# A change to a kernel

A Trainium2 kernel in raw Bass. Each change is traced through the code before it is run; then its result is given, and at the end why.

## The inputs

From the reference program:

~~~python
D_MODEL = 1024
BATCH = 1
SEQ = 512
DEPTH = 2
CHUNK = 64
EPS = 1e-6
D_RNN = 1536
RNN_BLOCKS = 16
BLOCK_W = D_RNN // RNN_BLOCKS
CONV_WIDTH = 4
LRU_C = 8.0
HEAD_DIM = 64
N_Q_HEADS = D_MODEL // HEAD_DIM
N_KV_HEADS = 2
GROUP = N_Q_HEADS // N_KV_HEADS
WINDOW = 128
WINDOW_CHUNKS = WINDOW // CHUNK
KEYS_PER_BLOCK = WINDOW_CHUNKS * CHUNK
NEG_INF = -1e30
D_FF = ((8 * D_MODEL // 3 + 255) // 256) * 256
kernel_name = "yoco_rglru_swa_sink_alibi_sandwich"
_drawn_inputs = setup_inputs
def setup_inputs(seed: int = 0) -> dict:
    key = jax.random.key(seed)
    ks = jax.random.split(key, 24)
    n_a = DEPTH // 2
    n_b = DEPTH - n_a
    f32 = jnp.float32
    nrm = lambda k, shape, fan: jax.random.normal(k, shape, f32) * fan ** -0.5
    gain = lambda k, shape: 1.0 + 0.05 * jax.random.normal(k, shape, f32)
    a0 = jax.random.uniform(ks[9], (n_a, D_RNN), f32, 0.9, 0.999)
    sig = a0 ** (1.0 / LRU_C)
    return {
        "x": jax.random.normal(ks[0], (BATCH, SEQ, D_MODEL), f32),
        "a_w_in": nrm(ks[1], (n_a, D_MODEL, 2 * D_RNN), D_MODEL),
        "a_conv_w": nrm(ks[2], (n_a, CONV_WIDTH, D_RNN), CONV_WIDTH),
        "a_conv_b": 0.01 * jax.random.normal(ks[3], (n_a, D_RNN), f32),
        "a_w_rg": nrm(ks[4], (n_a, RNN_BLOCKS, BLOCK_W, BLOCK_W), BLOCK_W),
        "a_b_rg": 0.01 * jax.random.normal(ks[5], (n_a, RNN_BLOCKS, BLOCK_W), f32),
        "a_w_ig": nrm(ks[6], (n_a, RNN_BLOCKS, BLOCK_W, BLOCK_W), BLOCK_W),
        "a_b_ig": 0.01 * jax.random.normal(ks[7], (n_a, RNN_BLOCKS, BLOCK_W), f32),
        "a_lam": jnp.log(sig / (1.0 - sig)),
        "a_w_out": nrm(ks[8], (n_a, D_RNN, D_MODEL), D_RNN),
        "kv_norm": gain(ks[10], (D_MODEL,)),
        "w_kv": nrm(ks[11], (D_MODEL, 2 * N_KV_HEADS * HEAD_DIM), D_MODEL),
        "b_w_q": nrm(ks[12], (n_b, D_MODEL, N_Q_HEADS * HEAD_DIM), D_MODEL),
        "b_sinks": jax.random.normal(ks[13], (n_b, N_Q_HEADS), f32),
        "b_w_o": nrm(ks[14], (n_b, N_Q_HEADS * HEAD_DIM, D_MODEL), N_Q_HEADS * HEAD_DIM),
        "ffn_w_gu": nrm(ks[15], (DEPTH, D_MODEL, 2 * D_FF), D_MODEL),
        "ffn_w_down": nrm(ks[16], (DEPTH, D_FF, D_MODEL), D_FF),
        "mix_pre": gain(ks[17], (DEPTH, D_MODEL)),
        "mix_post": gain(ks[18], (DEPTH, D_MODEL)),
        "ffn_pre": gain(ks[19], (DEPTH, D_MODEL)),
        "ffn_post": gain(ks[20], (DEPTH, D_MODEL)),
    }
def setup_inputs(seed=0):
    import zlib
    import numpy as np
    out = dict(_drawn_inputs(seed))
    spreads = {}
    factors = {'a_b_rg': 23.658, 'a_b_ig': 8.0}
    for name, (base, spread) in spreads.items():
        noise = np.random.default_rng([zlib.crc32(name.encode()), seed]).standard_normal(out[name].shape)
        drawn = base * np.exp(spread * noise) if base else spread * noise
        out[name] = __import__('jax').numpy.asarray(drawn.astype(out[name].dtype))
    for name, factor in factors.items():
        out[name] = (out[name] * factor).astype(out[name].dtype)
    return out
~~~

## The kernel

This version passes the check below. Parts that the changes do not touch are left out, as marked.

~~~python
import concourse.bass as bass
from concourse import mybir
from contextlib import ExitStack
F32 = mybir.dt.float32
F32R = mybir.dt.float32r
I32 = mybir.dt.int32
ALU = mybir.AluOpType
ACT = mybir.ActivationFunctionType
AX = mybir.AxisListType
P = 128
D, S, R, FF = 1024, 512, 1536, 2816
DC, RC, FC = D // P, R // P, FF // P
TC = S // P
BW = 96
HD, HEADS, CHUNK = 64, 16, 64
EPS = 1e-6
MASKED = 1e33
W_COLS = 1024
CREDIT = 8
T_IN = 0
T_OUT = T_IN + 32
T_GU = [T_OUT + 16, 0]
T_DN = [T_GU[0] + 44, 0]
T_KV = T_DN[0] + 32
T_Q = T_KV + 4
T_O = T_Q + 8
T_GU[1] = T_O + 8
T_DN[1] = T_GU[1] + 44
DN_K = [6, 5, 6, 5]
DN_AT = [0, 6, 11, 17]
RI_AT = [0, 256, 640 - 128]
RI_PAIRS = [[0, 1], [0, 1, 2], [1, 2]]
RI_COLS = 896
IN_RAW = [0, 1, 2, 3, None, None, 0, 1]
PREP = {"mix": 0, "ffn0": 1, "kv": 2, "q": 3, "ffn1": 4}
SQS = {"mix": 0, "ffn0": 1, "kv": 2, "ffn1": 3}
RES = {"ffn0": 0, "kv": 1, "ffn1": 2, "out": 3}
BLOCK_NORM = {"post_mix0": 0, "post_ffn0": 1, "post_mix1": 2, "post_ffn1": 3}
NORM = {"mix": 0, "post_mix0": 1, "ffn0": 2, "post_ffn0": 3, "kv": 4, "post_mix1": 5, "ffn1": 6, "post_ffn1": 7}
# ... lines 40 to 45 stand in the diff
    def inc(self, ins):
        ins.then_inc(self.sem, 1)
        self.n += 1
        return self.n + self.shift
def repeat(eng, times, count, per_turn, body):
    if times <= 0:
        return
    start = count.n
    with eng.Fori(0, times) as i:
        count.shift = i * per_turn
        body(i)
        assert count.n - start == per_turn, (count.n - start, per_turn)
    count.n, count.shift = start + times * per_turn, 0
def trunk(nc, x, a_w_in, a_conv_w, a_conv_b, a_w_rg, a_b_rg, a_w_ig, a_b_ig, a_lam, a_w_out,
# ... lines 60 to 62 left out
    def sb(name, shape, dt=F32, offset=None):
        n = 4
        for d in shape[1:]:
            n *= d
        if offset is None:
            offset = at["top"]
            at["top"] += (n + 31) // 32 * 32
        at[name] = offset
        return nc.alloc_sbuf_tensor_at(name, shape, dt, offset=offset)
# ... lines 72 to 89 left out
    dist = sb("dist", [P, 3 * CHUNK])
    slopes = sb("slopes", [P, HEADS])
    sinks_in = sb("sinks_in", [P, HEADS])
    sinks = sb("sinks", [P, DC, TC, 2])
    rstd = sb("rstd", [P, S])
# ... lines 95 to 101 left out
    xp = sb("xp", [P, S + 4])
    xc = sb("xc", [P, 3, S])
    xc_hi = sb("xc_hi", [P, 3, S], F32R)
    xc_lo = sb("xc_lo", [P, 3, S], F32R)
    gate = sb("gate", [P, 3, S])
    t_i = sb("t_i", [P, 3, S])
    t_u = sb("t_u", [P, 3, S])
    root = scratch[:, 0:3, :]
    decay = sb("decay", [P, S])
    state = scratch[:, 3, :]
    end_a = at["top"]
    at["top"] = U
    hid_hi = sb("hid_hi", [P, FC, S], F32R)
    hid_lo = sb("hid_lo", [P, FC, S], F32R)
    end_f = at["top"]
    at["top"] = U
    o_hi = sb("o_hi", [P, DC, S], F32R)
# ... lines 119 to 127 stand in the diff
    v_hi = sb("v_hi", [P, TC, P], F32R)
    v_lo = sb("v_lo", [P, TC, P], F32R)
    va_hi = sb("va_hi", [P, TC, P], F32R)
    va_lo = sb("va_lo", [P, TC, P], F32R)
    s_sb = sb("s_sb", [P, 2, TC, 2, 3 * CHUNK])
    p_hi = sb("p_hi", [P, 2, 4 * P], F32R)
    p_lo = sb("p_lo", [P, 2, 4 * P], F32R)
    sm = sb("sm", [P, 2, 6, 2 * TC])
    end_b = at["top"]
    o_tok = sb("o_tok", [P, DC, S], F32, U)
# ... lines 138 to 144 left out
    o_v = b_w_o[0].rearrange("(g c d) n -> g d c n", g=2, d=HD)
# ... lines 146 to 148 left out
    with ExitStack() as ctx:
        banks = [ctx.enter_context(nc.psum_tensor(f"bank{b}", [P, S], F32)) for b in range(6)]
        o_ps = ctx.enter_context(nc.psum_tensor("o_ps", [P, TC, 2, P], F32))
        stat = o_ps[:, 2:4, :, :].rearrange("p j g n -> p (j g n)")
        def sem(name):
            return ctx.enter_context(nc.semaphore(name))
        x_landed = [sem(f"x_landed{c}") for c in range(TC)]
# ... lines 156 to 168 left out
        tiles_done = sem("tiles_done")
# ... lines 170 to 197 left out
        hidlo_ready = sem("hidlo_ready")
        mix_free = sem("mix_free")
        sum_ready = sem("sum_ready")
        dve_steps = sem("dve_steps")
        kv_read = sem("kv_read")
        khi_ready = sem("khi_ready")
# ... lines 204 to 217 stand in the diff
        o_ready = sem("o_ready")
        ohi_ready = sem("ohi_ready")
        olo_ready = sem("olo_ready")
        ot_ready = sem("ot_ready")
        otok_ready = sem("otok_ready")
        block = ctx.enter_context(nc.Block())
        @block.sync
        def _(sp):
            uses = [0, 0, 0, 0]
            def load(t, slot, lag, src, cols, part=(0, P)):
                sp.lower_ap_dma(src)
                sp.wait_ge(w_lo_ready, CREDIT + t - lag + 1)
                dst = raw[part[0]:part[1], slot, 0:cols]
                return sp.dma_start(dst.rearrange("p (k n) -> p k n", n=P), src)
            for c in range(TC):
# ... lines 233 to 240 left out
            sp.dma_start(sinks_in[:, :], b_sinks[0:1, :].broadcast_to([P, HEADS])).then_inc(params_landed, 16)
            sp.wait_ge(zero_ready, 1)
            def group(g):
                t = T_IN + 8 * g
                lags = [2, 2, 6, 8 - 0, None, None, 6, 6]
                for p in range(8):
                    if IN_RAW[p] is None:
# ... lines 248 to 250 left out
                        sp.wait_ge(w_lo_ready, CREDIT + t + p - 8 + 1)
                        for (b, r0, n, k, p0), src in zip(ri_parts, blocks):
                            lo = RI_AT[k] + BW * b
                            sp.dma_start(ri_raw[p0:p0 + n, p - 4, lo:lo + BW], src).then_inc(ri_landed[p - 4], 16)
                    else:
                        half, m = (1, 3 * g + p) if p < 3 else (0, 3 * g + (0, 0, 0, 0, 0, 0, 1, 2)[p])
                        src = win_v[:, :, half, bass.ds(m, 1), :].rearrange("p k o c -> p k (o c)")
                        load(t + p, IN_RAW[p], lags[p], src, W_COLS).then_inc(raw_landed[IN_RAW[p]], 16)
            with sp.Fori(0, 4) as g:
                group(g)
            with sp.Fori(0, 4) as i:
                for s in range(4):
                    m, half = 2 * i + s // 2, s % 2
                    load(T_OUT + 4 * i + s, s, 2 if s < 2 else 4, wout_v[:, 6 * half:6 * half + 6, bass.ds(P * m, P)],
                         6 * P).then_inc(raw_landed[s], 16)
            def ffn(f):
                with sp.Fori(0, FC // 2) as i:
                    for s in range(4):
                        m, up = 2 * i + s // 2, s % 2
                        load(T_GU[f] + 4 * i + s, s, 4, gu_v[f][:, :, up, bass.ds(P * m, P)],
                             W_COLS).then_inc(raw_landed[s], 16)
# ... lines 272 to 278 left out
            with sp.Fori(0, 2) as i:
                for s in range(4):
# ... lines 281 to 283 left out
                    sp.wait_ge(w_lo_ready, CREDIT + T_Q + m - 4 + 1)
# ... lines 285 to 287 left out
            with sp.Fori(0, 2) as i:
                for s in range(4):
# ... lines 290 to 292 left out
                    sp.wait_ge(w_lo_ready, CREDIT + T_O + m - 4 + 1)
# ... lines 294 to 303 left out
        def _(pool):
            steps = Count(pool_steps)
            def then(ins):
                pool.wait_ge(pool_steps, steps.inc(ins))
# ... lines 308 to 319 left out
        def _(act):
            steps = Count(act_steps)
            landed = [0, 0, 0, 0]
            def split_hi(t, slot, raw_slot, count, cols):
                act.wait_ge(raw_landed[raw_slot], 16 * count)
                act.wait_ge(tiles_done, CREDIT + t - 4 + 1)
                nc.scalar.copy(w_hi[:, slot, 0:cols], raw[:, raw_slot, 0:cols]).then_inc(w_hi_ready, 1)
            def split_ri(t, g, slot, which):
                act.wait_ge(ri_landed[which], 96 * (g + 1))
                act.wait_ge(tiles_done, CREDIT + t - 4 + 1)
                nc.scalar.copy(w_hi[:, slot, 0:RI_COLS], ri_raw[:, which, :]).then_inc(w_hi_ready, 1)
            def prep(k, stage, gain_col, dst_hi, squares=True):
                nc.scalar.mul(dst_hi[:, k, :], h[:, k, :], gains[:, gain_col + k:gain_col + k + 1]).then_inc(xhi_ready, 1)
# ... lines 333 to 337 left out
            def root_of_mean(norm):
# ... lines 339 to 342 left out
                nc.scalar.activation(std, stat, ACT.Sqrt, bias=eps[:, 0:1], scale=1.0 / D).then_inc(std_ready, 1)
            act.sem_inc(ri_free, 3)
            act.sem_inc(mix_free, 2)
            act.wait_ge(lam_abs, 1)
            nc.scalar.activation(sp_t[:, 1, :], sp_t[:, 0, :], ACT.Exp, scale=-1.0).then_inc(lam_exp, 1)
            act.wait_ge(params_ready, 1)
            for k in range(DC):
                act.wait_ge(xt_ready, k + 1)
                nc.scalar.copy(h[:, k, :], banks[4 + k % 2][:, :]).then_inc(h_copied, 1)
                act.wait_ge(h_copied, k + 1)
                nc.scalar.mul(x_hi[:, k, :], h[:, k, :], gains[:, G_MIX_PRE + k:G_MIX_PRE + k + 1]).then_inc(xhi_ready, 1)
# ... lines 354 to 360 left out
            def group(g, last=False):
# ... lines 362 to 373 left out
                for p in range(3):
# ... lines 375 to 377 left out
                    nc.scalar.activation(xc[:, p, :], xp[:, 1:S + 1], ACT.Identity, bias=rnn[:, bass.ds(R_CONV_B + c, 1)],
                                         scale=rnn[:, bass.ds(R_CONV_W + c, 1)]).then_inc(tap_ready, 1)
                    act.wait_ge(conv_ready, c + 1)
                    nc.scalar.copy(xc_hi[:, p, :], xc[:, p, :]).then_inc(xchi_ready, 1)
# ... lines 382 to 387 left out
                act.wait_ge(tiles_done, CREDIT + t + 4 + 1)
                for j in range(3):
                    ins = nc.scalar.activation(t_u[:, j, :], banks[3 + j][:, :], ACT.Tanh,
                                               bias=half_b[:, bass.ds(3 * g + j, 1)], scale=0.5)
                    ins.then_inc(ri_free, 1)
                ahead(5)
                act.wait_ge(tiles_done, CREDIT + t + 5 + 1)
                for j in range(3):
                    nc.scalar.activation(t_i[:, j, :], banks[3 + j][:, :], ACT.Tanh,
                                         bias=half_b[:, bass.ds(RC + 3 * g + j, 1)], scale=0.5).then_inc(ri_free, 1)
# ... lines 398 to 418 left out
            def out_chunk(stage, m, par, gain_col, t):
                n = DC * OUTS[stage] + m
                act.wait_ge(tiles_done, CREDIT + t + 1)
# ... lines 422 to 437 left out
            base = [8 + 4, 8 + 4, 4 + 4, 4 + 4]
# ... lines 439 to 445 left out
            def ffn(f, base):
                residual(f"ffn{f}", f"post_mix{f}", G_FFN_PRE + DC * f, x_hi)
                root_of_mean(f"ffn{f}")
                def pairs(i, last=False):
                    for a in range(2):
                        n = FC * f + 2 * i + a
                        for s in (2 * a, 2 * a + 1):
                            slot = (s + 3) % 4
# ... lines 454 to 462 left out
                b2 = [n + FC // 2 for n in base]
                def down(m, par, last=False):
                    for s in range(4):
                        slot = (s + 3) % 4
                        cols = DN_K[slot] * P
                        if last and s > 0:
                            cols = 4 * P if f == 0 else 0
                        if cols:
                            split_hi(T_DN[f] + 4 * m + s + 3, slot, slot, b2[slot] + m + (2 if s > 0 else 1), cols)
                    out_chunk(f"ffn{f}", m, par, G_FFN_POST + DC * f, T_DN[f] + 4 * m + 3)
                def two(i, last=False):
                    down(2 * i, 0)
                    down(2 * i + 1, 1, last)
                repeat(act, DC // 2 - 1, steps, 0, two)
                two(DC // 2 - 1, last=True)
                return [n + DC for n in b2]
            base = ffn(0, base)
# ... lines 480 to 488 stand in the diff
            act.wait_ge(kv_read, 1)
            nc.scalar.copy(k_hi[:, :], kv[:, 0, :]).then_inc(khi_ready, 1)
            act.wait_ge(v_turned, 1)
# ... lines 492 to 555 stand in the diff
                act.wait_ge(ot_ready, k + 1)
                nc.scalar.copy(o_tok[:, k, :], banks[4 + k % 2][:, :]).then_inc(otok_ready, 1)
        @block.vector
        def _(dve):
            v = nc.vector
            steps = Count(dve_steps)
            def then(ins):
                dve.wait_ge(dve_steps, steps.inc(ins))
            def split_lo(t, slot, raw_slot, cols):
                dve.wait_ge(w_hi_ready, t + 1)
                v.tensor_tensor(w_lo[:, slot, 0:cols], raw[:, raw_slot, 0:cols], w_hi[:, slot, 0:cols].bitcast(F32),
                                ALU.subtract).then_inc(w_lo_ready, 1)
            def split_lo_ri(t, slot, which):
                dve.wait_ge(w_hi_ready, t + 1)
                v.tensor_tensor(w_lo[:, slot, 0:RI_COLS], ri_raw[:, which, :], w_hi[:, slot, 0:RI_COLS].bitcast(F32),
                                ALU.subtract).then_inc(w_lo_ready, 1)
            def input_lo(k, stage, gain_col, hi, lo):
                dve.wait_ge(xhi_ready, DC * PREP[stage] + k + 1)
                v.scalar_tensor_tensor(out=lo[:, k, :], in0=h[:, k, :], scalar=gains[:, gain_col + k:gain_col + k + 1],
                                       in1=hi[:, k, :].bitcast(F32), op0=ALU.mult, op1=ALU.subtract).then_inc(x_ready, 1)
            def reciprocal_of_root(norm):
                dve.wait_ge(std_ready, NORM[norm] + 1)
                v.reciprocal(rstd[:, :], std).then_inc(rstd_ready, 1)
                dve.wait_ge(rstd_ready, NORM[norm] + 1)
# ... lines 580 to 587 stand in the diff
            then(v.tensor_copy(rnn[:, :], banks[1][:, 0:R_ROWS]))
            lam = rnn[:, R_LAM:R_LAM + RC]
            v.tensor_scalar(half_b[:, :], rnn[:, R_BRG:R_BRG + 2 * RC], 0.5, None, ALU.mult)
            v.tensor_scalar(sp_t[:, 3, :], lam, -1.0, 0.0, ALU.mult, ALU.max)
            then(v.tensor_scalar(sp_t[:, 2, :], lam, -1.0, None, ALU.mult))
            v.tensor_tensor(sp_t[:, 0, :], sp_t[:, 2, :], lam, ALU.max).then_inc(lam_abs, 1)
            dve.wait_ge(lam_exp, 1)
            then(v.tensor_scalar(sp_t[:, 0, :], sp_t[:, 1, :], 2.0, None, ALU.add))
            then(v.reciprocal(sp_t[:, 0, :], sp_t[:, 0, :]))
            then(v.tensor_tensor(sp_t[:, 1, :], sp_t[:, 1, :], sp_t[:, 0, :], ALU.mult))
            then(v.tensor_tensor(sp_t[:, 2, :], sp_t[:, 1, :], sp_t[:, 1, :], ALU.mult))
            then(v.tensor_scalar(sp_t[:, 0, :], sp_t[:, 2, :], 1.0 / 15, 1.0 / 13, ALU.mult, ALU.add))
            for n in (11, 9, 7, 5, 3, 1):
                then(v.tensor_tensor(sp_t[:, 0, :], sp_t[:, 0, :], sp_t[:, 2, :], ALU.mult))
                then(v.tensor_scalar(sp_t[:, 0, :], sp_t[:, 0, :], 1.0 / n, None, ALU.add))
            then(v.tensor_tensor(sp_t[:, 0, :], sp_t[:, 0, :], sp_t[:, 1, :], ALU.mult))
            then(v.tensor_scalar(sp_t[:, 0, :], sp_t[:, 0, :], 2.0, None, ALU.mult))
            then(v.tensor_tensor(sp_t[:, 0, :], sp_t[:, 0, :], sp_t[:, 3, :], ALU.add))
# ... lines 606 to 614 left out
            v.memset(dist[CHUNK:P, 0:CHUNK], MASKED).then_inc(params_ready, 1)
# ... lines 616 to 622 left out
            def group(g, last=False):
# ... lines 624 to 636 left out
                for j in range(3):
                    c = 3 * g + j
                    dve.wait_ge(tiles_done, CREDIT + t + j + 1)
                    v.tensor_tensor(xp[:, 4:S + 4], banks[j][:, :], rstd[:, :], ALU.mult).then_inc(xp_ready, 1)
                    ahead(j)
                    dve.wait_ge(tap_ready, c + 1)
                    for k in range(1, 4):
                        ins = v.scalar_tensor_tensor(out=xc[:, j, :], in0=xp[:, 1 + k:S + 1 + k],
# ... lines 645 to 651 left out
                def gate_in(j):
                    dve.wait_ge(tiles_done, CREDIT + t + (3, 6, 7)[j] + 1)
                    v.tensor_tensor(gate[:, j, :], banks[j][:, :], rstd[:, :], ALU.mult).then_inc(gate_ready, 1)
                def recurrence(j):
# ... lines 656 to 665 left out
                    v.tensor_tensor(gate[:, j, :], state, gate[:, j, :], ALU.mult).then_inc(y_ready, 1)
                def y_low(j):
                    c = 3 * g + j
                    dve.wait_ge(yhi_ready, c + 1)
                    v.tensor_tensor(y_lo[:, bass.ds(c, 1), :].rearrange("p o n -> p (o n)"), gate[:, j, :],
                                    y_hi[:, bass.ds(c, 1), :].rearrange("p o n -> p (o n)").bitcast(F32),
                                    ALU.subtract).then_inc(ylo_ready, 1)
# ... lines 673 to 689 left out
            def sum_squares(stage, m):
                n = DC * OUTS[stage] + m
                dve.wait_ge(mix_free, 2 + n + 1)
                v.tensor_tensor(sq_sum, sq_sum, sq[:, 0, :], ALU.add).then_inc(sum_ready, 1)
# ... lines 694 to 703 left out
            def residual(stage, norm, gain_col=None, hi=None, lo=None):
                reciprocal_of_root(norm)
                for k in range(DC):
                    then(v.tensor_tensor(mix[:, k, :], mix[:, k, :], rstd[:, :], ALU.mult))
                    v.tensor_tensor(h[:, k, :], h[:, k, :], mix[:, k, :], ALU.add).then_inc(h_ready, 1)
# ... lines 709 to 712 left out
            def ffn(f):
                residual(f"ffn{f}", f"post_mix{f}", G_FFN_PRE + DC * f, x_hi, x_lo)
                reciprocal_of_root(f"ffn{f}")
                def pairs(i, last=False):
                    for a in range(2):
                        n = FC * f + 2 * i + a
                        for s in (2 * a, 2 * a + 1):
                            slot = (s + 3) % 4
                            split_lo(T_GU[f] + 4 * i + s + 3, slot, slot, DN_K[slot] * P if last and s > 0 else W_COLS)
                        dve.wait_ge(tiles_done, CREDIT + T_GU[f] + 4 * i + 2 * a + 1 + 1)
                        v.tensor_tensor(scratch[:, a, :], banks[2 * a][:, :], rstd[:, :], ALU.mult).then_inc(g_ready, 1)
# ... lines 724 to 731 left out
                        v.tensor_tensor(hid_lo[:, at_m, :].rearrange("p o n -> p (o n)"), scratch[:, 2 + a, :],
                                        hid_hi[:, at_m, :].rearrange("p o n -> p (o n)").bitcast(F32),
                                        ALU.subtract).then_inc(hidlo_ready, 1)
                repeat(dve, FC // 2 - 1, steps, 0, pairs)
# ... lines 736 to 738 left out
                def down(m, last=False):
                    for s in range(4):
                        slot = (s + 3) % 4
                        cols = DN_K[slot] * P
                        if last and s > 0:
                            cols = 4 * P if f == 0 else 0
                        if cols:
                            split_lo(T_DN[f] + 4 * m + s + 3, slot, slot, cols)
                    sum_squares(f"ffn{f}", m)
                repeat(dve, DC - 1, steps, 0, down)
                down(DC - 1, last=True)
            ffn(0)
# ... lines 751 to 758 stand in the diff
            v.tensor_tensor(kv[:, 1, :], banks[1][:, :], rstd[:, :], ALU.mult)
            v.tensor_tensor(kv[:, 0, :], banks[0][:, :], rstd[:, :], ALU.mult).then_inc(kv_read, 1)
            dve.wait_ge(khi_ready, 1)
            v.tensor_tensor(k_lo[:, :], kv[:, 0, :], k_hi[:, :].bitcast(F32), ALU.subtract)
            dve.wait_ge(vhi_ready, 2)
            v.tensor_tensor(v_lo[:, :, :], banks[3][:, :].rearrange("p (j n) -> p j n", n=P), v_hi[:, :, :].bitcast(F32),
                            ALU.subtract)
            v.tensor_tensor(va_lo[0:HD, 1:TC, :], banks[2][0:HD, P:S].rearrange("p (j n) -> p j n", n=P),
# ... lines 767 to 851 stand in the diff
        def _(pe):
            def products(ps, hi_w, lo_w, hi_x, lo_x, first, final):
                nc.tensor.matmul(ps, hi_w, hi_x, start=first, stop=False)
                nc.tensor.matmul(ps, hi_w, lo_x, start=False, stop=False)
                return nc.tensor.matmul(ps, lo_w, hi_x, start=False, stop=final)
            def tile(ps, slot, at, k, first, final, hi=x_hi, lo=x_lo):
                cols = slice(at * P, at * P + P)
                return products(ps, w_hi[:, slot, cols], w_lo[:, slot, cols], hi[:, k, :], lo[:, k, :], first, final)
            def tile_ready(t):
                pe.wait_ge(w_lo_ready, CREDIT + t + 1)
# ... lines 862 to 865 left out
            pe.sem_inc(tiles_done, CREDIT)
# ... lines 867 to 879 left out
            def block_gates(g):
                for which in range(2):
# ... lines 882 to 885 left out
                    for m in range(3):
                        pe.wait_ge(ri_free, 6 * g + 3 * which + m + 1)
                        ks = RI_PAIRS[m]
# ... lines 889 to 893 left out
                    ins.then_inc(tiles_done, 1)
            def t_slot(p):
                return p % 4
            def xg_tile(g, p, n, bank):
# ... lines 898 to 904 left out
                ins.then_inc(tiles_done, 1)
# ... lines 906 to 912 left out
            for k in range(DC):
# ... lines 914 to 916 left out
                for p in range(3):
# ... lines 918 to 920 left out
                    if k == DC - 1:
                        ins.then_inc(tiles_done, 1)
# ... lines 923 to 930 left out
            def w_out(i, first=False):
                for s in range(4):
# ... lines 933 to 941 left out
                    ins.then_inc(tiles_done, 1)
# ... lines 943 to 948 left out
            def ffn(f):
                sum_block(f"post_mix{f}", f"mix{f}")
                def pair(n, a, first=False):
# ... lines 952 to 954 left out
                    for k in range(DC):
                        if first:
                            pe.wait_ge(x_ready, DC * PREP[f"ffn{f}"] + k + 1)
                        for u in range(2):
                            ins = tile(banks[2 * a + u][:, :], 2 * a + u, k, k, k == 0, k == DC - 1)
                            if k == DC - 1:
                                ins.then_inc(tiles_done, 1)
# ... lines 962 to 968 left out
                def down(m, par, first=False):
                    pe.wait_ge(mix_free, DC * OUTS[f"ffn{f}"] + m + 1)
                    for s in range(4):
# ... lines 972 to 977 left out
                        ins.then_inc(tiles_done, 1)
# ... lines 979 to 985 left out
            for k in range(DC):
                pe.wait_ge(x_ready, DC * PREP["kv"] + k + 1)
                for u in range(2):
                    s = 2 * (k // 4) + u
                    if k % 4 == 0:
                        tile_ready(T_KV + s)
                    ins = tile(banks[u][:, :], s, k % 4, k, k == 0, k == DC - 1, xkv_hi, xkv_lo)
                    if k % 4 == 3:
                        ins.then_inc(tiles_done, 1)
                sum_chunk("kv", k)
            pe.wait_ge(kv_read, 1)
            for j in range(TC):
                ins = nc.tensor.transpose(banks[3][:, j * P:(j + 1) * P], kv[:, 1, j * P:(j + 1) * P], ident[:, :])
# ... lines 999 to 1036 stand in the diff
                    for g in range(2):
# ... lines 1038 to 1074 stand in the diff
                for k in range(DC):
                    ins = tile(banks[4 + s % 2][:, :], s, k, k, k == 0, k == DC - 1, o_hi, o_lo)
                ins.then_inc(tiles_done, 1)
            with pe.Fori(0, 2) as i:
                for s in range(4):
                    w_o(4 * i + s, s)
            ffn(1)
            sum_block("post_ffn1", "ffn1")
            for k in range(DC):
# ... lines 1084 to 1086 left out
                for c in range(TC):
# ... lines 1088 to 1106 left out
~~~

## The check

Each version is built for the chip and then run in the instruction-level simulator with its race detector on. The run must end, and the outputs must be finite and agree with the reference within bounds. A version can fail by a data race, a semaphore race, a deadlock, NaN or inf, wrong values, a read of memory that it has not written, or a refusal by the build. The simulator fills memory that was never written with NaN and refuses most reads of bytes that still belong to an earlier tile.

## Change 1, to the kernel above

~~~diff
--- before.py
+++ after.py
@@ -40,6 +40,13 @@
 OUTS = {"mix0": 0, "ffn0": 1, "mix1": 2, "ffn1": 3}
 G_MIX_PRE, G_MIX_POST, G_FFN_PRE, G_FFN_POST, G_KV, G_ROWS = 0, 16, 32, 48, 64, 72
 R_CONV_W, R_CONV_B, R_BRG, R_BIG, R_LAM, R_ROWS = 0, 48, 60, 72, 84, 96
+PAIRS_H = HEADS // 2
+STEPS = range(-1, PAIRS_H + 1)
+Q_BANK = [4, 1] + [5] * 6
+Q_PARTS = [range(0), range(0, 3), range(3, 6), range(6, 8)]
+def o_half(m, j):
+    pair, half = (m - 2, 1) if j == 0 else (m - 1, 0) if j == 2 else (-1, 0)
+    return (pair, half) if 0 <= pair < PAIRS_H else None
 class Count:
     def __init__(self, sem):
         self.sem, self.n, self.shift = sem, 0, 0
@@ -119,9 +126,9 @@
     o_lo = sb("o_lo", [P, DC, S], F32R)
     xkv_hi = sb("xkv_hi", [P, DC, S], F32R, at["o_hi"])
     xkv_lo = sb("xkv_lo", [P, DC, S], F32R, at["o_lo"])
-    q = sb("q", [P, DC, S])
-    q_hi = sb("q_hi", [P, S], F32R)
-    q_lo = sb("q_lo", [P, S], F32R)
+    q = sb("q", [P, 2, S])
+    q_hi = sb("q_hi", [P, 2, S], F32R)
+    q_lo = sb("q_lo", [P, 2, S], F32R)
     kv = sb("kv", [P, 2, S])
     k_hi = sb("k_hi", [P, S], F32R)
     k_lo = sb("k_lo", [P, S], F32R)
@@ -204,14 +211,16 @@
         v_turned = sem("v_turned")
         vhi_ready = sem("vhi_ready")
         v_ready = sem("v_ready")
-        q_free = sem("q_free")
+        q_read = sem("q_read")
         qhi_ready = sem("qhi_ready")
         qlo_ready = sem("qlo_ready")
         s_ready = sem("s_ready")
-        s_free = sem("s_free")
+        s_read = sem("s_read")
         max_ready = sem("max_ready")
         p_exp = sem("p_exp")
-        p_ready = sem("p_ready")
+        den_ready = sem("den_ready")
+        p0_ready = sem("p0_ready")
+        p1_ready = sem("p1_ready")
         pt_ready = sem("pt_ready")
         phi_ready = sem("phi_ready")
         plo_ready = sem("plo_ready")
@@ -480,9 +489,9 @@
             split_hi(T_KV + 3, 3, 3, base[3] + 1, 4 * P)
             residual("kv", "post_ffn0", G_KV, xkv_hi)
             root_of_mean("kv")
-            for s in range(2):
-                split_hi(T_Q + s, s, s, base[s] + 3, W_COLS)
             base = [n + 1 for n in base]
+            for s in range(3):
+                split_hi(T_Q + s, s, s, base[s] + 2, W_COLS)
             for k in range(DC):
                 nc.scalar.mul(x_hi[:, k, :], h[:, k, :], gains[:, G_MIX_PRE + DC + k:G_MIX_PRE + DC + k + 1])\
                     .then_inc(xhi_ready, 1)
@@ -492,64 +501,68 @@
             nc.scalar.copy(v_hi[:, :, :], banks[3][:, :].rearrange("p (j n) -> p j n", n=P)).then_inc(vhi_ready, 1)
             nc.scalar.copy(va_hi[0:HD, 1:TC, :], banks[2][0:HD, P:S].rearrange("p (j n) -> p j n", n=P))\
                 .then_inc(vhi_ready, 1)
-            def q_tiles(i, last=False):
-                for s in range(4):
-                    slot = (s + 2) % 4
-                    t = T_Q + 4 * i + s + 2
-                    split_hi(t, slot, slot, base[slot] + 2 * i + (4 if s >= 2 else 2), W_COLS)
-            repeat(act, 1, steps, 0, q_tiles)
-            q_tiles(1, last=True)
-            base = [n + 4 for n in base]
-            def softmax(m, b):
-                act.wait_ge(max_ready, m + 1)
-                for j in range(TC):
+            def q_high(m):
+                act.wait_ge(q_read, m + 1)
+                nc.scalar.copy(q_hi[:, m % 2, :], q[:, m % 2, :]).then_inc(qhi_ready, 1)
+            def exponentials(m, js):
+                if js[0] == 0:
+                    act.wait_ge(max_ready, m + 1)
+                for j in js:
                     c0 = CHUNK if j == 0 else 0
                     for g in range(2):
-                        nc.scalar.activation(s_sb[:, b, j, g, c0:], s_sb[:, b, j, g, c0:], ACT.Exp,
-                                             bias=sm[:, b, 1, 2 * j + g:2 * j + g + 1],
-                                             accum_out=sm[:, b, 3, 2 * j + g:2 * j + g + 1])
-                nc.scalar.activation(sm[:, b, 4, :], sm[:, b, 2, :], ACT.Exp).then_inc(p_exp, 1)
-            def q_high(m):
-                if not isinstance(m, int) or m > 0:
-                    act.wait_ge(s_ready, TC * m)
-                nc.scalar.copy(q_hi[:, :], q[:, bass.ds(m, 1), :].rearrange("p o n -> p (o n)")).then_inc(qhi_ready, 1)
-            def turned(m, b):
+                        n = 2 * j + g
+                        nc.scalar.activation(s_sb[:, m % 2, j, g, c0:], s_sb[:, m % 2, j, g, c0:], ACT.Exp,
+                                             bias=sm[:, m % 2, 1, n:n + 1], accum_out=sm[:, m % 2, 3, n:n + 1])
+                if js[-1] == TC - 1:
+                    nc.scalar.activation(sm[:, m % 2, 4, :], sm[:, m % 2, 2, :], ACT.Exp).then_inc(p_exp, 1)
+            def p_high(n):
+                act.wait_ge(pt_ready, n + 1)
+                if n % TC > 0:
+                    nc.scalar.copy(p_hi[0:HD, n % 2, 2 * P:], banks[2 + n % 2][0:HD, 2 * P:])
+                nc.scalar.copy(p_hi[:, n % 2, 0:2 * P], banks[2 + n % 2][:, 0:2 * P]).then_inc(phi_ready, 1)
+            def o_high(m, half):
+                act.wait_ge(o_ready, 2 * m + half + 1)
+                js = slice(2 * half, 2 * half + 2)
+                for g in range(2):
+                    rows = slice(HD * g, HD * g + HD)
+                    ins = nc.scalar.copy(o_hi[rows, m, :].rearrange("p (j n) -> p j n", n=P)[:, js, :],
+                                         o_ps[rows, js, g, :])
+                ins.then_inc(ohi_ready, 1)
+            q_high(0)
+            q_high(1)
+            for m in STEPS:
                 for j in range(TC):
-                    n = TC * m + j
-                    act.wait_ge(pt_ready, n + 1)
-                    if j > 0:
-                        nc.scalar.copy(p_hi[0:HD, j % 2, 2 * P:], banks[4 + j % 2][0:HD, 2 * P:])
-                    nc.scalar.copy(p_hi[:, j % 2, 0:2 * P], banks[4 + j % 2][:, 0:2 * P]).then_inc(phi_ready, 1)
-                act.wait_ge(o_ready, m + 1)
-                for g in range(2):
-                    ins = nc.scalar.copy(
-                        o_hi[HD * g:HD * g + HD, bass.ds(m, 1), :].rearrange("p o (j n) -> p (o j) n", n=P),
-                        o_ps[HD * g:HD * g + HD, :, g, :])
-                ins.then_inc(ohi_ready, 1)
-            act.wait_ge(q_free, 2 + DC)
-            q_high(0)
-            def heads(i, last=False):
-                for b in range(2):
-                    m = 2 * i + b
-                    softmax(m, b)
-                    if not (last and b == 1):
-                        q_high(m + 1)
-                    turned(m, b)
-            repeat(act, DC // 2 - 1, steps, 0, heads)
-            heads(DC // 2 - 1, last=True)
+                    if j == 0 and 2 <= m + 2 < PAIRS_H:
+                        q_high(m + 2)
+                    if 0 <= TC * m + j - 3 < TC * PAIRS_H:
+                        p_high(TC * m + j - 3)
+                    if j < 2 and 0 <= m < PAIRS_H:
+                        exponentials(m, range(2 * j, 2 * j + 2))
+                    if j == 1 and m + 4 < PAIRS_H + 3:
+                        t = m + 4
+                        split_hi(T_Q + t, t % 4, t % 4, base[t % 4] + 2 * (t // 4 + 1), W_COLS)
+                    if j == 2 and 0 <= m < PAIRS_H:
+                        act.wait_ge(den_ready, m + 1)
+                        for n in range(TC):
+                            c0 = CHUNK if n == 0 else 0
+                            ins = nc.scalar.mul(s_sb[:, m % 2, n, 1, c0:], s_sb[:, m % 2, n, 1, c0:],
+                                                sm[:, m % 2, 5, 2 * n + 1:2 * n + 2])
+                        ins.then_inc(p1_ready, 1)
+                    if o_half(m, j):
+                        o_high(*o_half(m, j))
+            base = [n + 4 for n in base]
             def w_o(i, last=False):
                 for s in range(4):
-                    slot = (s + 2) % 4
-                    t = T_O + 4 * i + s + 2
-                    if last and s >= 2:
+                    slot = (s + 3) % 4
+                    t = T_O + 4 * i + s + 3
+                    if last and s >= 1:
                         split_hi(t, slot, slot, base[slot] + 4 + 1, W_COLS)
                     else:
-                        split_hi(t, slot, slot, base[slot] + 2 * i + (4 if s >= 2 else 2), W_COLS)
+                        split_hi(t, slot, slot, base[slot] + 2 * i + (4 if s >= 1 else 2), W_COLS)
                     out_chunk("mix1", 4 * i + s, s % 2, G_MIX_POST + DC, T_O + 4 * i + s)
             repeat(act, 1, steps, 0, w_o)
             w_o(1, last=True)
             base = [n + 4 for n in base]
-            split_hi(T_GU[1] + 2, 2, 2, base[2] + 1, W_COLS)
             base = ffn(1, base)
             residual("out", "post_ffn1", None)
             for k in range(DC):
@@ -580,8 +593,6 @@
             dve.sem_inc(w_lo_ready, CREDIT)
             dve.sem_inc(gate_ready, 3)
             dve.sem_inc(gu_free, 2)
-            dve.sem_inc(q_free, 2)
-            dve.sem_inc(s_free, 2)
             dve.sem_inc(sum_ready, 1)
             dve.wait_ge(rows_ready, 2)
             v.tensor_copy(gains[:, :], banks[0][:, 0:G_ROWS])
@@ -751,8 +762,8 @@
             split_lo(T_KV + 3, 3, 3, 4 * P)
             residual("kv", "post_ffn0", G_KV, xkv_hi, xkv_lo)
             reciprocal_of_root("kv")
-            split_lo(T_Q, 0, 0, W_COLS)
-            split_lo(T_Q + 1, 1, 1, W_COLS)
+            for s in range(3):
+                split_lo(T_Q + s, s, s, W_COLS)
             for k in range(DC):
                 input_lo(k, "q", G_MIX_PRE + DC, x_hi, x_lo)
             dve.wait_ge(tiles_done, CREDIT + T_KV + 3 + 1)
@@ -767,85 +778,91 @@
                             va_hi[0:HD, 1:TC, :].bitcast(F32), ALU.subtract).then_inc(v_ready, 1)
             for b in range(2):
                 then(v.memset(s_sb[:, b, 0, :, 0:CHUNK], -1e30))
-            def q_tiles(i, last=False):
-                for s in range(4):
-                    slot = (s + 2) % 4
-                    split_lo(T_Q + 4 * i + s + 2, slot, slot, W_COLS)
-                    m = 4 * i + s
-                    dve.wait_ge(tiles_done, CREDIT + T_Q + m + 1)
-                    v.scalar_tensor_tensor(out=q[:, bass.ds(m, 1), :].rearrange("p o n -> p (o n)"),
-                                           in0=banks[s % 2][:, :], scalar=HD ** -0.5, in1=rstd[:, :], op0=ALU.mult,
-                                           op1=ALU.mult).then_inc(q_free, 1)
-            repeat(dve, 1, steps, 0, q_tiles)
-            q_tiles(1, last=True)
+            def q_in(m):
+                dve.wait_ge(tiles_done, CREDIT + T_Q + m + 1)
+                v.scalar_tensor_tensor(out=q[:, m % 2, :], in0=banks[Q_BANK[m]][:, :], scalar=HD ** -0.5, in1=rstd[:, :],
+                                       op0=ALU.mult, op1=ALU.mult).then_inc(q_read, 1)
             def q_low(m):
                 dve.wait_ge(qhi_ready, m + 1)
-                v.tensor_tensor(q_lo[:, :], q[:, bass.ds(m, 1), :].rearrange("p o n -> p (o n)"),
-                                q_hi[:, :].bitcast(F32), ALU.subtract).then_inc(qlo_ready, 1)
-            def row_max(m, b):
-                for j in range(TC):
-                    n = TC * m + j
-                    dve.wait_ge(s_ready, n + 1)
-                    c0 = CHUNK if j == 0 else 0
-                    for g in range(2):
-                        ins = v.scalar_tensor_tensor(out=s_sb[:, b, j, g, c0:], in0=dist[:, c0:],
-                                                     scalar=slopes[:, bass.ds(m + DC * g, 1)],
-                                                     in1=banks[2 * g + j % 2][:, c0:3 * CHUNK], op0=ALU.mult, op1=ALU.add)
-                    ins.then_inc(s_free, 1)
-                dve.wait_ge(s_free, 2 + TC * (m + 1))
+                v.tensor_tensor(q_lo[:, m % 2, :], q[:, m % 2, :], q_hi[:, m % 2, :].bitcast(F32), ALU.subtract)\
+                    .then_inc(qlo_ready, 1)
+            def biased(m, j):
+                dve.wait_ge(s_ready, TC * m + j + 1)
+                c0 = CHUNK if j == 0 else 0
+                for g in range(2):
+                    head = m + PAIRS_H * g
+                    ins = v.scalar_tensor_tensor(out=s_sb[:, m % 2, j, g, c0:], in0=dist[:, c0:],
+                                                 scalar=slopes[:, head:head + 1], in1=banks[g][:, c0:3 * CHUNK],
+                                                 op0=ALU.mult, op1=ALU.add)
+                ins.then_inc(s_read, 1)
+            def row_max(m):
+                b = m % 2
+                dve.wait_ge(s_read, TC * (m + 1))
                 then(v.tensor_reduce(sm[:, b, 0, :], s_sb[:, b, :, :, :].rearrange("p j g w -> p (j g) w"), AX.X, ALU.max))
-                sink = sinks[:, bass.ds(m, 1), :, :].rearrange("p o j g -> p (o j g)")
+                sink = sinks[:, m, :, :].rearrange("p j g -> p (j g)")
                 then(v.tensor_tensor(sm[:, b, 0, :], sm[:, b, 0, :], sink, ALU.max))
                 v.tensor_scalar(sm[:, b, 1, :], sm[:, b, 0, :], -1.0, None, ALU.mult)
                 v.tensor_tensor(sm[:, b, 2, :], sink, sm[:, b, 0, :], ALU.subtract).then_inc(max_ready, 1)
-                dve.wait_ge(max_ready, m + 1)
-            def normalise(m, b):
+            def normalise(m):
+                b = m % 2
                 dve.wait_ge(p_exp, m + 1)
                 then(v.tensor_tensor(sm[:, b, 5, :], sm[:, b, 3, :], sm[:, b, 4, :], ALU.add))
-                then(v.reciprocal(sm[:, b, 5, :], sm[:, b, 5, :]))
+                v.reciprocal(sm[:, b, 5, :], sm[:, b, 5, :]).then_inc(den_ready, 1)
+                dve.wait_ge(den_ready, m + 1)
+                for n in range(TC):
+                    c0 = CHUNK if n == 0 else 0
+                    ins = v.tensor_scalar(s_sb[:, b, n, 0, c0:], s_sb[:, b, n, 0, c0:], sm[:, b, 5, 2 * n:2 * n + 1],
+                                          None, ALU.mult)
+                ins.then_inc(p0_ready, 1)
+            def p_low(n):
+                dve.wait_ge(phi_ready, n + 1)
+                bank = banks[2 + n % 2]
+                if n % TC > 0:
+                    v.tensor_tensor(p_lo[0:HD, n % 2, 2 * P:], bank[0:HD, 2 * P:], p_hi[0:HD, n % 2, 2 * P:].bitcast(F32),
+                                    ALU.subtract)
+                v.tensor_tensor(p_lo[:, n % 2, 0:2 * P], bank[:, 0:2 * P], p_hi[:, n % 2, 0:2 * P].bitcast(F32),
+                                ALU.subtract).then_inc(plo_ready, 1)
+            def o_low(m, half):
+                dve.wait_ge(ohi_ready, 2 * m + half + 1)
+                js = slice(2 * half, 2 * half + 2)
+                for g in range(2):
+                    rows = slice(HD * g, HD * g + HD)
+                    lo = o_lo[rows, m, :].rearrange("p (j n) -> p j n", n=P)[:, js, :]
+                    hi = o_hi[rows, m, :].rearrange("p (j n) -> p j n", n=P)[:, js, :]
+                    ins = v.tensor_tensor(lo, o_ps[rows, js, g, :], hi.bitcast(F32), ALU.subtract)
+                ins.then_inc(olo_ready, 1)
+            q_in(0)
+            q_in(1)
+            q_low(0)
+            q_low(1)
+            for m in STEPS:
                 for j in range(TC):
-                    c0 = CHUNK if j == 0 else 0
-                    for g in range(2):
-                        ins = v.tensor_scalar(s_sb[:, b, j, g, c0:], s_sb[:, b, j, g, c0:],
-                                              sm[:, b, 5, 2 * j + g:2 * j + g + 1], None, ALU.mult)
-                ins.then_inc(p_ready, 1)
-            def turned(m, b):
-                for j in range(TC):
-                    dve.wait_ge(phi_ready, TC * m + j + 1)
-                    if j > 0:
-                        v.tensor_tensor(p_lo[0:HD, j % 2, 2 * P:], banks[4 + j % 2][0:HD, 2 * P:],
-                                        p_hi[0:HD, j % 2, 2 * P:].bitcast(F32), ALU.subtract)
-                    v.tensor_tensor(p_lo[:, j % 2, 0:2 * P], banks[4 + j % 2][:, 0:2 * P],
-                                    p_hi[:, j % 2, 0:2 * P].bitcast(F32), ALU.subtract).then_inc(plo_ready, 1)
-                dve.wait_ge(ohi_ready, m + 1)
-                for g in range(2):
-                    lo = o_lo[HD * g:HD * g + HD, bass.ds(m, 1), :].rearrange("p o (j n) -> p (o j) n", n=P)
-                    hi = o_hi[HD * g:HD * g + HD, bass.ds(m, 1), :].rearrange("p o (j n) -> p (o j) n", n=P)
-                    ins = v.tensor_tensor(lo, o_ps[HD * g:HD * g + HD, :, g, :], hi.bitcast(F32), ALU.subtract)
-                ins.then_inc(olo_ready, 1)
-            q_low(0)
-            row_max(0, 0)
-            q_low(1)
-            def heads_ahead(i, last=False):
-                for b in range(2):
-                    m = 2 * i + b
-                    normalise(m, b)
-                    if not (last and b == 1):
-                        row_max(m + 1, 1 - b)
-                    turned(m, b)
-                    if not last:
-                        q_low(m + 2)
-            repeat(dve, DC // 2 - 1, steps, 8, heads_ahead)
-            heads_ahead(DC // 2 - 1, last=True)
+                    if j == 0:
+                        if 2 <= m + 2 < PAIRS_H:
+                            q_in(m + 2)
+                        if 0 <= m < PAIRS_H:
+                            row_max(m)
+                    if j == 1:
+                        if 2 <= m + 2 < PAIRS_H:
+                            q_low(m + 2)
+                        if m + 4 < PAIRS_H + 3:
+                            split_lo(T_Q + m + 4, m % 4, m % 4, W_COLS)
+                    if j == 2 and 0 <= m < PAIRS_H:
+                        normalise(m)
+                    if m + 1 < PAIRS_H:
+                        biased(m + 1, j)
+                    if 0 <= TC * m + j - 3 < TC * PAIRS_H:
+                        p_low(TC * m + j - 3)
+                    if o_half(m, j):
+                        o_low(*o_half(m, j))
             clear_sum()
             def w_o(i, last=False):
                 for s in range(4):
-                    slot = (s + 2) % 4
-                    split_lo(T_O + 4 * i + s + 2, slot, slot, W_COLS)
+                    slot = (s + 3) % 4
+                    split_lo(T_O + 4 * i + s + 3, slot, slot, W_COLS)
                     sum_squares("mix1", 4 * i + s)
             repeat(dve, 1, steps, 0, w_o)
             w_o(1, last=True)
-            split_lo(T_GU[1] + 2, 2, 2, W_COLS)
             ffn(1)
             residual("out", "post_ffn1")
         @block.tensor
@@ -999,38 +1016,40 @@
             for j in range(1, TC):
                 ins = nc.tensor.transpose(banks[2][0:HD, j * P:(j + 1) * P], kv[:, 1, j * P - HD:j * P], ident[:, :])
             ins.then_inc(v_turned, 1)
-            def q_chunk(m, s, first=False):
-                tile_ready(T_Q + m)
-                pe.wait_ge(q_free, m + 1)
-                for k in range(DC):
-                    if first:
+            def q_chunk(m, ks):
+                if ks[0] == 0:
+                    tile_ready(T_Q + m)
+                    if m >= 3:
+                        pe.wait_ge(q_read, m)
+                for k in ks:
+                    if m == 0:
                         pe.wait_ge(x_ready, DC * PREP["q"] + k + 1)
-                    ins = tile(banks[s % 2][:, :], s, k, k, k == 0, k == DC - 1)
-                ins.then_inc(tiles_done, 1)
-            for s in range(4):
-                q_chunk(s, s, first=(s == 0))
-            with pe.Fori(0, 1) as i:
-                for s in range(4):
-                    q_chunk(4 * i + 4 + s, s)
-            pe.wait_ge(v_ready, 1)
-            pe.wait_ge(q_free, 2 + DC)
-            def scores(m):
-                pe.wait_ge(qlo_ready, m + 1)
-                for j in range(TC):
-                    pe.wait_ge(s_free, TC * m + j + 1)
-                    c0 = CHUNK if j == 0 else 0
-                    keys = slice(j * P - CHUNK + c0, j * P + P)
-                    for g in range(2):
-                        rows = slice(HD * g, HD * g + HD)
-                        qs = slice(j * P, (j + 1) * P)
-                        ins = products(banks[2 * g + j % 2][:, c0:3 * CHUNK], q_hi[rows, qs], q_lo[rows, qs],
-                                       k_hi[rows, keys], k_lo[rows, keys], True, True)
-                    ins.then_inc(s_ready, 1)
-            def turn(m, b, j):
-                n = TC * m + j
-                if not isinstance(n, int) or n >= 2:
+                    ins = tile(banks[Q_BANK[m]][:, :], m % 4, k, k, k == 0, k == DC - 1)
+                if ks[-1] == DC - 1:
+                    ins.then_inc(tiles_done, 1)
+            def scores(m, j):
+                if j == 0:
+                    pe.wait_ge(qlo_ready, m + 1)
+                if m > 0 or j > 0:
+                    pe.wait_ge(s_read, TC * m + j)
+                else:
+                    pe.wait_ge(q_read, 2)
+                c0 = CHUNK if j == 0 else 0
+                keys = slice(j * P - CHUNK + c0, j * P + P)
+                for g in range(2):
+                    rows = slice(HD * g, HD * g + HD)
+                    qs = slice(j * P, (j + 1) * P)
+                    ins = products(banks[g][:, c0:3 * CHUNK], q_hi[rows, m % 2, qs], q_lo[rows, m % 2, qs],
+                                   k_hi[rows, keys], k_lo[rows, keys], True, True)
+                ins.then_inc(s_ready, 1)
+            def turn(n):
+                m, j, b = n // TC, n % TC, n // TC % 2
+                if j == 0:
+                    pe.wait_ge(p0_ready, m + 1)
+                    pe.wait_ge(p1_ready, m + 1)
+                if n >= 2:
                     pe.wait_ge(plo_ready, n - 1)
-                bank = banks[4 + j % 2]
+                bank = banks[2 + n % 2]
                 for g in range(2):
                     ins = nc.tensor.transpose(bank[:, g * P:(g + 1) * P], s_sb[:, b, j, g, CHUNK:3 * CHUNK], ident[:, :])
                 if j > 0:
@@ -1038,37 +1057,35 @@
                         ins = nc.tensor.transpose(bank[0:HD, (2 + g) * P:(3 + g) * P], s_sb[:, b, j, g, 0:CHUNK],
                                                   ident[:, :])
                 ins.then_inc(pt_ready, 1)
-            def values(m, j):
-                pe.wait_ge(plo_ready, TC * m + j + 1)
+            def values(n):
+                m, j = n // TC, n % TC
+                pe.wait_ge(plo_ready, n + 1)
+                if m > 0 and j % 2 == 0:
+                    pe.wait_ge(olo_ready, 2 * m - 1 + j // 2)
                 o = o_ps[:, j, :, :].rearrange("p g n -> p (g n)")
-                both = slice(0, 2 * P)
-                ins = products(o, v_hi[:, j, :], v_lo[:, j, :], p_hi[:, j % 2, both], p_lo[:, j % 2, both], True, j == 0)
+                both, before = slice(0, 2 * P), slice(2 * P, 4 * P)
+                ins = products(o, v_hi[:, j, :], v_lo[:, j, :], p_hi[:, n % 2, both], p_lo[:, n % 2, both], True, j == 0)
                 if j > 0:
-                    before = slice(2 * P, 4 * P)
-                    ins = products(o, va_hi[0:HD, j, :], va_lo[0:HD, j, :], p_hi[0:HD, j % 2, before],
-                                   p_lo[0:HD, j % 2, before], False, True)
-                return ins
-            scores(0)
-            def heads(i, last=False):
-                for b in range(2):
-                    m = 2 * i + b
-                    if not (last and b == 1):
-                        scores(m + 1)
-                    pe.wait_ge(p_ready, m + 1)
-                    turn(m, b, 0)
-                    turn(m, b, 1)
-                    if not isinstance(m, int) or m > 0:
-                        pe.wait_ge(olo_ready, m)
-                    for j in range(TC):
-                        ins = values(m, j)
-                        if j + 2 < TC:
-                            turn(m, b, j + 2)
+                    ins = products(o, va_hi[0:HD, j, :], va_lo[0:HD, j, :], p_hi[0:HD, n % 2, before],
+                                   p_lo[0:HD, n % 2, before], False, True)
+                if j % 2:
                     ins.then_inc(o_ready, 1)
-            heads(0)
-            with pe.Fori(0, DC // 2 - 2) as i:
-                heads(i + 1)
-            heads(DC // 2 - 1, last=True)
-            pe.wait_ge(olo_ready, DC)
+            pe.wait_ge(kv_read, 1)
+            q_chunk(0, range(DC))
+            q_chunk(1, range(DC))
+            q_chunk(2, range(DC))
+            pe.wait_ge(v_ready, 1)
+            for m in STEPS:
+                for j in range(TC):
+                    if m + 1 < PAIRS_H:
+                        scores(m + 1, j)
+                    if 3 <= m + 3 < PAIRS_H and Q_PARTS[j]:
+                        q_chunk(m + 3, Q_PARTS[j])
+                    if 0 <= TC * m + j - 3 < TC * PAIRS_H:
+                        turn(TC * m + j - 3)
+                    if 0 <= TC * m + j - 4 < TC * PAIRS_H:
+                        values(TC * m + j - 4)
+            pe.wait_ge(olo_ready, 2 * PAIRS_H)
             def w_o(m, s):
                 tile_ready(T_O + m)
                 pe.wait_ge(mix_free, DC * OUTS["mix1"] + m + 1)
~~~

### Trace

1. The diff in order.
- Constants: adds `PAIRS_H` = 8, `STEPS` = -1..8, `Q_BANK` = [4,1,5,5,5,5,5,5], `Q_PARTS`, `o_half`.
- SBUF: `q` shrinks from 8 blocks to 2; `q_hi` and `q_lo` grow from one block to two.
- Semaphores: `q_free`, `s_free`, `p_ready` become `q_read`, `s_read`, `den_ready`, `p0_ready`, `p1_ready`; the seeds of the old ones go.
- Scalar: three Q tiles split ahead; a step loop of `q_high`, `p_high`, `exponentials`, `split_hi`, half of the scaling, `o_high` per half; `w_o` shifted to lead 3; the lone `T_GU[1] + 2` split goes.
- Vector: the mirror, with `q_in`, `biased`, `row_max`, `normalise`, `p_low`, `o_low`.
- Tensor: Q chunks in banks 4, 1, 5, scores in banks 0 and 1, turns in banks 2 and 3, `o_ready` once per half, final wait `olo_ready` on `2 * PAIRS_H`.

2. Space. `q` drops 6 blocks of 2048 bytes; `q_hi` and `q_lo` add one each. The total falls by 8192 bytes, so space is not a concern.

3. Do the weight tiles and their landing counts still match? Old `T_Q + s` waited for `base[s] + 3` before the increment of `base`; new waits `base[s] + 2` after it, the same number. In the loop `t = m + 4` runs 3..10 for m = -1..6, with counts `2 * (t // 4 + 1)`: t=3 gives 2, t=4..7 give 4, t=8..10 give 6. The old code gave 2, 4 and 6 for the same tiles. `w_o` then takes `T_O + 3` at +2 after `base` rises by 4, which is 6, and `T_O + 4` at 8; its last trip takes `T_GU[1]`+0..2 at +5. The removed extra split is covered there. The sequence of t is unbroken on both engines.

4. Is a weight slot overwritten early? `split_hi` waits `tiles_done` for t - 4. At step m it needs chunk m, issued at step m - 3 or in the prologue. Closed by `act.wait_ge(tiles_done, CREDIT + t - 4 + 1)`.

5. Are the Q banks safe? Chunk 1 goes to bank 1 after `pe.wait_ge(kv_read, 1)`, and `scores(0, 0)` waits `q_read` 2 before reusing bank 1. Chunk 3 into bank 5 waits `q_read` 3, produced by `q_in(2)` at step 0. Chunk 7 at step 4 waits 7, from `q_in(6)` at step 4, j = 0. Those waits close it.

6. Can `q_high(m + 2)` overwrite `q_hi[m % 2]` while `scores(m)` reads it? Chunk 2 is issued before any scores, so `tiles_done` alone does not order it. But `q_in(2)` comes on VectorE after `biased(0, 3)`, which waited `s_ready` 4. So `q_read` 3 implies scores(0) finished; for later m the same queue order holds, `biased(m, 3)` at step m - 1 preceding `q_in(m + 2)` at step m. `q_low` is later on that queue, so `q_lo` is covered too.

7. Is `s_sb[b]` rewritten while a turn reads it? `biased(m+1, j)` replaces data of pair m-1. It waits for `scores(m+1, j)`, at index 4m+j on the PE. `turn(4(m-1)+j)` sits at index 4m+j-1, before it. The Trainium skill, in its TensorE page, says matmuls start and complete in program order, and its transpose is a matmul. So `s_ready` covers the turn.

8. Softmax order. ScalarE multiplies the g = 1 half after `den_ready`; that follows `p_exp`, whose increment is on the last activation, so the in-place exponentials have completed. `sm[..., 5, :]` is rewritten at m+2 only after `p_exp` m+3, later than the scaling on ScalarE's strict FIFO queue. `turn(4m)` waits both `p0_ready` and `p1_ready`. The scalar multiply takes a [P,1] scale, as `prep` does with `gains`. All operands look legal.

9. Probability buffers. `p_high(n)` overwrites `p_hi[n % 2]`, read by `values(n-2)` at index n+2; `turn(n)` is at index n+3, so `pt_ready` follows it. `turn(n)` waits `plo_ready` n-1, freeing its bank.

10. Does `o_ps` stay safe by halves? A partition of `o_ps` holds 4096 bytes, two banks; j = 0,1 fill one, j = 2,3 the other. `values` with m > 0 waits `olo_ready` 2m-1 at j=0 (pair m-1, half 0) and 2m at j=2 (pair m-1, half 1). For m=7: 13 and 14. Within a half, j=1's `start` clears bits of a finished j=0 group, whose data stays.

11. Cross-engine progress in a middle step, m = 3. PE j=0 `values(8)` needs `olo_ready` 3, from `o_low(1, 0)` at step 2, j=2. PE j=2 `values(10)` needs `olo_ready` 4, from `o_low(1, 1)` at step 3, j=0. `turn(12)` at j=3 needs the normalisation at j=2 on both engines, which needs `p_exp` from j=1. No cycle appears.

12. Now the end of the loop. Does `STEPS` reach far enough for each delayed stage? The last step is 8, so the last index is 4·8+3 = 35. `values` takes index minus 4, up to 31: complete, and `o_ready` reaches 16. `turn`, `p_high` and `p_low` take index minus 3: n = 31 falls at index 34, complete.

13. And `o_half`? The line is `(m - 2, 1) if j == 0 else (m - 1, 0) if j == 2`. Half 0 of pairs 0..7 falls at m = 1..8, j=2: eight calls. Half 1 of pair p falls at m = p + 2, j=0: pairs 0..6 at m = 2..8, seven calls. Pair 7, half 1, would need m = 9, but `range(-1, PAIRS_H + 1)` stops at 8. `values(31)` finishes only at step 8, j=3, after the last j=0 slot.

14. Is that half taken after the loop? ScalarE goes straight to `base = [n + 4 for n in base]` and `w_o`; VectorE goes to `clear_sum()` and `w_o`. Neither calls `o_high` or `o_low` again. `olo_ready` is incremented only in `o_low`, once a call, so it stops at 15.

15. Who waits for it? The PE executes `pe.wait_ge(olo_ready, 2 * PAIRS_H)`, that is 16, before `w_o`. It stays there. ScalarE's `w_o` splits `T_O + 3` and then waits in `out_chunk` for `tiles_done` of `T_O`, which the PE never gives; VectorE's `split_lo` and `sum_squares` stall behind it.

16. Weighing: races on `q_hi`, `s_sb`, `p_hi`, `sm` and the PSUM banks close by the orders above. The missing final half is certain on every schedule: 15 increments against a wait for 16, with no other source. The forecast is that attention runs nearly to its end, and then TensorE waits for ever before the output projection.

Verdict before the run: it deadlocks (chance of passing: 2 in 100).

### Result

The version deadlocked.

~~~text
DeadlockException: Deadlock detected!
simulate(): machine quiescent with 14 timeline(s) still parked — deadlock:
  The program has branches, so an instruction said to be still to come may never run.
  Core 0: PE is stuck at I-5707 (RegisterMove, just after kernel.py:873): olo_ready (Sem174) is 15 and must be >= 16. Everything found on this core that adds to it has run; DVE I-3213 (TensorTensor, kernel.py:832) is the last in program order.
  Core 0: ACT is stuck at I-1698 (Activation, kernel.py:431): tiles_done (Sem12
~~~

## Trying a fix

Steps 13 to 15 found this fault. The message's olo_ready (Sem174) at 15 against 16 at PE is the call o_low(7, 1) missing at step 9, which STEPS leaves out. ACT's parked wait at kernel.py:431 is downstream, and the message is cut there.

~~~diff
--- before.py
+++ after.py
@@ -42,5 +42,5 @@
 R_CONV_W, R_CONV_B, R_BRG, R_BIG, R_LAM, R_ROWS = 0, 48, 60, 72, 84, 96
 PAIRS_H = HEADS // 2
-STEPS = range(-1, PAIRS_H + 1)
+STEPS = range(-1, PAIRS_H + 2)
 Q_BANK = [4, 1] + [5] * 6
 Q_PARTS = [range(0), range(0, 3), range(3, 6), range(6, 8)]
~~~

Step 9, j = 0 calls o_high(7, 1) and o_low(7, 1); the first needs o_ready 16, already given by values(31), and the second brings olo_ready to 16. Every other guard is false at m = 9, including o_half(9, 2), whose pair is 8. No buffer or weight count changes. The remaining risk is a fault in w_o or ffn(1), hidden so far; the shifted splits and landing counts agree there. Chance of passing: 92 in 100.

The patched version passed the check.

The run confirms the repair: the wait for 16 is met, and `w_o` and `ffn(1)` end with values within bounds; the patched version was not run on a chip. The patch cures the fault, because step 9 also writes the last half of `o_hi` and `o_lo`, and it gives up no overlap or part of the change. Another place is `o_half`: half 1 of `m - 1` at `j == 3` would fit the old range, untested.

## Why change 1 failed

The deciding rule is arithmetic in the code: a wait for at least a count is met only if the increments issued add up to that count, so the last item of a delayed stage must be reached, by the range of the loop or by a call after it. Before the change `turned(m, b)` finished pair m's output in the same call, so eight calls met `pe.wait_ge(olo_ready, DC)`. A chip would hang too: the Trainium skill, in its page on debugging hangs, names unsatisfiable semaphore waits as a cause.

The trace in hindsight. Steps 13 to 15 decided it, and the run bore them out.

One clause in step 15 is too broad: "VectorE's `split_lo` and `sum_squares` stall behind it". The first `split_lo` after `clear_sum()`, for `T_O + 3`, has its wait met, because ScalarE splits that tile before `out_chunk` and, of the PE's work, needs only Q chunk 7. VectorE likely stops first in `sum_squares`, on `mix_free`, and only its later `split_lo` calls wait behind that; the increments of `mix_free` for these chunks and the body of `clear_sum` are in left-out lines.

The other counts hold on recounting. The patched version keeps the orderings closed in steps 4 to 11, and its run reported no race there; it settles nothing about the chip.

To carry over. When a step loop delays stages by different amounts, compute for each stage the step at which its last item falls and compare it with the end of the range; an item past the end needs a longer range, an earlier slot or a call after the loop. Then count the increments against the final wait.
